# A change to a kernel

A Trainium2 kernel in Tile. Each change is traced through the code before it is run; then its result is given, and at the end why.

## The inputs

From the reference program:

~~~python
D_MODEL = 2048
BATCH = 1
SEQ = 512
DEPTH = 1
DEC_BATCH = 8
DEC_SEQ = 16
PAST_LEN = 256
CHUNK = 64
MIX_WIDTH = D_MODEL
CONV_WIDTH = MIX_WIDTH // 2
CONV_KERNEL = 31
CONV_STATE = CONV_KERNEL - 1
HG_WIDTH = MIX_WIDTH - CONV_WIDTH
HG_HEAD_DIM = 128
HG_HEADS = HG_WIDTH // HG_HEAD_DIM
HG_BLOCK = CHUNK // 4
D_FF = ((8 * D_MODEL + 767) // 768) * 256
IN_COLS = 2 * CONV_WIDTH + 4 * HG_WIDTH
SPLITS = [CONV_WIDTH, 2 * CONV_WIDTH, 2 * CONV_WIDTH + HG_WIDTH,
          2 * CONV_WIDTH + 2 * HG_WIDTH, 2 * CONV_WIDTH + 3 * HG_WIDTH]
ALPHA = (2.0 * DEPTH) ** 0.25
BETA = (8.0 * DEPTH) ** -0.25
LN_EPS = 1e-5
kernel_name = "hymba_conformer_hgrn2_stream_step"
_first_inputs = setup_inputs
_narrow_inputs = setup_inputs
~~~

The reference program's inputs, by name, type and shape:

~~~text
x_prompt: float32 [1, 512, 2048]
x_sample: float32 [8, 16, 2048]
cache_conv: float32 [1, 8, 30, 1024]
state_hgrn: float32 [1, 8, 8, 128, 128]
w_in: float32 [1, 2048, 6144]
b_in: float32 [1, 6144]
w_dw: float32 [1, 31, 1024]
b_dw: float32 [1, 1024]
conv_norm_g: float32 [1, 1024]
conv_norm_b: float32 [1, 1024]
hg_lower_bounds: float32 [2, 1024]
hg_norm_g: float32 [1, 128]
w_out: float32 [1, 2048, 2048]
ln1_g: float32 [1, 2048]
ln1_b: float32 [1, 2048]
w_gate: float32 [1, 2048, 5632]
w_up: float32 [1, 2048, 5632]
w_down: float32 [1, 5632, 2048]
ln2_g: float32 [1, 2048]
ln2_b: float32 [1, 2048]
~~~

## The kernel

This version passes the check below. Parts that the changes do not touch are left out, as marked.

~~~python
from collections import deque
from contextlib import ExitStack
import numpy as np
import concourse.bass as bass
import concourse.tile as tile
from concourse import mybir
from concourse._compat import with_exitstack
F32 = mybir.dt.float32
F32R = mybir.dt.float32r
U8 = mybir.dt.uint8
AF = mybir.ActivationFunctionType
ALU = mybir.AluOpType
AX = mybir.AxisListType
PSUM = bass.MemoryType.PSUM
P = 128
D = 2048
KD = D // P
NTOK = 640
TH = NTOK // 2
SEQ = 512
NB = 8
LB = 16
CW = 1024
CT = CW // P
TAPS = 31
HIST = TAPS - 1
HEADS = 8
DFF = 5632
FT = DFF // P
QUADS = FT // 2
PAIRS_OUT = KD // 2
DOWN = (1, 2, 6, 7, 4, 5, 3)
EARLY = 20
ALPHA = 2.0 ** 0.25
EPS = 1e-5
DEFER = 4
NORM_AT = 6
PRODUCTS = ((1, 2), (6, 7), (5, 3), (4,))
STORED = ((4,), (6, 7), (5, 3))
BUDGET = 2.5
PER_TRANSFER = 84
SHARE = 0.8
SPARE = 1.8
MIXERS = "c0 c1 h0 c2 h1 c3 c4 h2 c5 h3 c6 c7 h4 h5 h6 h7".split()
LEVELS = (2, 4, 8, 16, 32, 64)
C_BIN = 0
C_WDW = C_BIN + 48
C_BDW = C_WDW + CT * TAPS
C_CNG = C_BDW + CT
C_CNB = C_CNG + CT
C_LB = C_CNB + CT
C_NG = C_LB + 2 * HEADS
C_L1G = C_NG + 1
C_L1B = C_L1G + KD
C_L2G = C_L1B + KD
C_L2B = C_L2G + KD
NPAR = C_L2B + KD
M_ID = 0
M_ONES = M_ID + P
M_PAIRS = M_ONES + P
M_STREAM = M_PAIRS + P
NCON = M_STREAM + NB
@with_exitstack
def kernel_body(ctx, tc, xT, cacheT, s_in, w_in, w_out, w_last, w_gate, w_up, w_down,
                               params, consts, masks, yT, conv_p, hg_p, conv_s, hg_s):
    nc = tc.nc
    vec, act, pool, pe = nc.vector, nc.scalar, nc.gpsimd, nc.tensor
    cp = ctx.enter_context(tc.tile_pool(name="cp", bufs=1))
    wp = ctx.enter_context(tc.tile_pool(name="wp", bufs=3))
    xp = ctx.enter_context(tc.tile_pool(name="xp", bufs=1))
    tp = ctx.enter_context(tc.tile_pool(name="tp", bufs=4))
    sp = ctx.enter_context(tc.tile_pool(name="sp", bufs=2))
    dp = ctx.enter_context(tc.tile_pool(name="dp", bufs=1, space=bass.MemoryType.DRAM))
    pg = ctx.enter_context(tc.tile_pool(name="pg", bufs=2, space=PSUM))
    ph = ctx.enter_context(tc.tile_pool(name="ph", bufs=2, space=PSUM))
    def psg():
        return pg.tile([P, 2, 512], F32, tag="g", name="psg")
    def psd():
        return ph.tile([P, 2, 512], F32, tag="h", name="psd")
    def psh():
        return ph.tile([P, 1024], F32, tag="h", name="psh")
    def tmp(shape=(P, NTOK)):
        return tp.tile(list(shape), F32, tag="tmp", name="tmp")
    ctx.enter_context(tc.manual_schedule(engines={mybir.EngineType.PE, mybir.EngineType.DVE, mybir.EngineType.Activation}))
    mixer = ExitStack()
    hp = mixer.enter_context(tc.tile_pool(name="hp", bufs=1))
    par = cp.tile([P, NPAR], F32, name="par")
    con = cp.tile([P, NCON], F32, name="con")
    msk = cp.tile([P, len(LEVELS), P // 2], U8, name="msk")
    def col(i):
        return par[:, i:i + 1]
    ident = con[:, M_ID:M_ID + P]
    ones = con[:, M_ONES:M_ONES + P]
    pairs = con[:, M_PAIRS:M_PAIRS + P]
    smask = con[:, M_STREAM:M_STREAM + NB]
    eps = cp.tile([P, 1], F32, name="eps")
    vec.memset(eps, EPS)
    warm = cp.tile([P, 1], F32, name="warm")
    def load_constants():
        nc.sync.dma_start(par, params)
        nc.sync.dma_start(con, consts)
        mraw = hp.tile([P, len(LEVELS), P // 2], F32, tag="s0", name="mraw")
        nc.sync.dma_start(mraw, masks)
        pool.tensor_copy(msk, mraw)
    lanes = []
    fillers = deque()
    credit = [0.0]
    def tick(budget=BUDGET):
        credit[0] = min(credit[0], 0.0) + budget
        for g in list(lanes):
            try:
                credit[0] -= next(g)
            except StopIteration:
                lanes.remove(g)
        for g in list(fillers):
            while credit[0] > 0:
                try:
                    cost = next(g)
                except StopIteration:
                    fillers.remove(g)
                    break
                if cost is None:
                    break
                credit[0] -= cost
    def fill():
        try:
            return next(fillers[0])
        except StopIteration:
            fillers.popleft()
            return 0.0
    def finish(g):
        for _ in g:
            pass
    def part(src, hi, lo, lows=None):
        act.copy(hi, src)
        low = lambda: vec.tensor_tensor(lo, src, hi.bitcast(F32), op=ALU.subtract)
        lows.append(low) if lows is not None else low()
    def columns(w, n=4):
        hi, lo = w
        return [(hi[:, P * q:P * (q + 1)], lo[:, P * q:P * (q + 1)]) for q in range(n)]
    feed = deque()
    sources = deque()
    ready = deque()
    lows = deque()
    rings = deque([wp] * 3)
    def take(ahead=None):
        if ahead is None:
            ahead = len(rings) - 1
        while (feed or sources) and len(ready) <= ahead:
            if not sources:
                sources.append(feed.popleft()())
            src = sources.popleft()
            n = src.shape[-1]
            hi, lo = (rings[0].tile([P, 512], F32R, tag=tag, name=tag, bufs=3 if rings[0] is wp else 1)[:, :n]
                      for tag in ("hi", "lo"))
# ... lines 156 to 163 left out
    def settle():
        while lows:
            lows.popleft()()
    def feed_weights(*srcs, offset=2500):
        raws = []
        def width(src):
            return src.shape[-1] * (src.shape[1] if len(src.shape) == 3 else 1)
        def raw():
            if not raws:
                with tc.high_priority(offset=offset):
                    t = wp.tile([P, 1024], F32, tag="raw", name="raw")
# ... lines 175 to 187 left out
    def split(kt, half, src, lows=None):
        t = xp.tile([P, 2, TH], F32R, tag=f"x{kt}_{half}", name="x")
        part(src, t[:, 0], t[:, 1], lows)
        return t[:, 0], t[:, 1]
    background = deque()
    since = [0]
    def mac(out, w, x, start, stop):
        since[0] += 3 * len(x)
        if since[0] >= PER_TRANSFER and background:
            since[0] = 0
            background.popleft()()
        for ps, (xh, xl) in zip(out, x):
            pe.matmul(ps, w[0], xh, start=start, stop=False)
            pe.matmul(ps, w[0], xl, start=False, stop=False)
        for ps, (xh, xl) in zip(out, x):
            pe.matmul(ps, w[1], xh, start=False, stop=stop)
    def gemm(xs, out, done, each=None):
        for u in range(4):
            ws = take()
            for q in range(4):
                kt = 4 * u + q
                mac(out, ws[q], xs[kt], kt == 0, kt == KD - 1)
            tick()
            settle()
            if u == 3:
                credit[0] -= done() or 0.0
            if each:
                each(u)
    xs = {}
    def load_x(kt):
        t = tmp()
        with tc.high_priority(offset=5000):
            nc.sync.dma_start(t, xT[:, kt])
        xs[kt] = [split(kt, h, t[:, TH * h:TH * (h + 1)]) for h in range(2)]
    def first_pair(outs):
        load_x(0)
        for u in range(4):
            ws = []
            for i, out in enumerate(outs):
                ws.append(take(0 if u == 0 else 1 if u < 3 else None))
                if u == 0 and i == 0:
                    continue
                for kt in range(4 * u, 4 * u + 4):
                    if kt + 1 < KD and kt + 1 not in xs:
                        load_x(kt + 1)
                    for j in range(2) if u == 0 else (i,):
                        mac(outs[j], ws[j][kt % 4], xs[kt], kt == 0, kt == KD - 1)
            if u == 1:
                load_constants()
# ... lines 237 to 239 left out
    lbt = cp.tile([P, 5 * HEADS], F32, name="lbt")
    lm, e0, e1, lb, oml = (lbt[:, HEADS * i:HEADS * (i + 1)] for i in range(5))
    def lower_bounds():
        l0, l1 = par[:, C_LB:C_LB + HEADS], par[:, C_LB + HEADS:C_LB + 2 * HEADS]
        vec.tensor_tensor(lm, l0, l1, op=ALU.max)
        vec.tensor_tensor(e0, l0, lm, op=ALU.subtract)
        vec.tensor_tensor(e1, l1, lm, op=ALU.subtract)
        act.activation(e0, e0, AF.Exp)
        act.activation(e1, e1, AF.Exp)
        vec.tensor_tensor(e1, e0, e1, op=ALU.add)
        vec.reciprocal(e1, e1)
        vec.tensor_tensor(lb, e0, e1, op=ALU.mult)
        vec.tensor_scalar(oml, lb, -1.0, 1.0, op0=ALU.mult, op1=ALU.add)
    def log_rsqrt(dst, v):
        act.activation(dst, v, AF.Ln)
        yield 0.0
        act.activation(dst, dst, AF.Exp, scale=-0.5)
    def newton(dst, v, scr):
        vec.tensor_tensor(scr, dst, dst, op=ALU.mult)
        vec.scalar_tensor_tensor(scr, scr, -0.5, v, op0=ALU.mult, op1=ALU.mult)
        vec.scalar_tensor_tensor(dst, scr, 1.5, dst, op0=ALU.add, op1=ALU.mult)
    def both(ps):
        return ps[:, :, :TH]
    def by_half(t):
        return t.rearrange("p (h n) -> p h n", h=2)
    HALF = QUADS * P
    s_d = {i: [dp.tile([P, HALF], F32, name=f"s{i}_{p}") for p in range(PAIRS_OUT)] for i in (5, 7, 6, 3)}
    def quarter_of(p, r, c):
        return w_down[2 * p + r, :, HALF * c:HALF * (c + 1)]
    def weight_sums():
        for terms in (lambda p: [(5, quarter_of(p, 1, 0), quarter_of(p, 1, 1)),
                                 (7, quarter_of(p, 0, 0), quarter_of(p, 1, 0))],
                      lambda p: [(6, s_d[5][p], quarter_of(p, 0, 0))],
                      lambda p: [(3, s_d[6][p], quarter_of(p, 0, 1))]):
            for p in range(PAIRS_OUT):
                for i, *two in terms(p):
                    for j in range(2):
                        out, x, y = (t[:, HALF // 2 * j:HALF // 2 * (j + 1)] for t in (s_d[i][p], *two))
                        background.append(lambda out=out, x=x, y=y: (act.dma_start(out, x),
                                                                     pool.dma_start(out, y, accum_op=ALU.add)))
    mixed = {}
    def new_mixed(i):
        if i % 2 == 0:
            mixed[i // 2, "pair"] = xp.tile([P, 2, NTOK], F32, tag=f"mx{i // 2}", name="mx")
        mixed[i] = mixed[i // 2, "pair"][:, i % 2]
        return mixed[i]
    def conv_tile(c):
        pb = psg()
        pa = psh().rearrange("p (h n) -> p h n", h=2) if c == 0 else psg()
        cv = new_mixed(c)
        u = hp.tile([P, HIST + SEQ], F32, tag="u", name="u", bufs=2)
        us = hp.tile([P, NB, HIST + LB], F32, tag="us", name="us", bufs=2)
        pool.memset(u[:, :HIST], 0.0)
        hist = tmp((P, NB, HIST))
        pool.dma_start(hist, cacheT[c])
        pool.tensor_copy(us[:, :, :HIST], hist)
        def streams(ap):
            return ap.rearrange("p (b l) -> p b l", b=NB)
        def gate():
            act.activation(by_half(cv), both(pb), AF.Sigmoid, bias=col(C_BIN + CT + c))
        def glu():
            for out, a, g in ((u[:, HIST:HIST + TH], pa[:, 0, :TH], cv[:, :TH]),
                              (u[:, HIST + TH:], pa[:, 1, :SEQ - TH], cv[:, TH:SEQ]),
                              (us[:, :, HIST:], streams(pa[:, 1, SEQ - TH:TH]), streams(cv[:, SEQ:]))):
                vec.scalar_tensor_tensor(out, a, col(C_BIN + c), g, op0=ALU.add, op1=ALU.mult)
            st = tmp((P, HIST * (NB + 1)))
            pool.tensor_copy(st[:, :HIST], u[:, SEQ:])
            pool.tensor_copy(streams(st[:, HIST:]), us[:, :, LB:])
            pool.dma_start(conv_p[c], st[:, :HIST])
            pool.dma_start(conv_s[c], st[:, HIST:])
            fillers.append(conv_taps(c, u, us))
            return 1.0
        oa, ob = [pa[:, 0, :TH], pa[:, 1, :TH]], [pb[:, 0, :TH], pb[:, 1, :TH]]
        if c == 0:
            first_pair([oa, ob])
            gate()
            glu()
        else:
            gemm(xs, ob, gate)
            gemm(xs, oa, glu)
    taps_done = [0]
    def conv_taps(c, u, us):
        cv = mixed[c]
        yp, ys = cv[:, :SEQ], cv[:, SEQ:].rearrange("p (b l) -> p b l", b=NB)
        w0 = C_WDW + c * TAPS
        for j in range(TAPS):
            for y, x in ((yp, u[:, j:j + SEQ]), (ys, us[:, :, j:j + LB])):
                if j == 0:
                    vec.tensor_scalar(y, x, col(w0), col(C_BDW + c), op0=ALU.mult, op1=ALU.add)
                else:
                    vec.scalar_tensor_tensor(y, x, col(w0 + j), y, op0=ALU.mult, op1=ALU.add)
            yield 0.93
        conv_sum(c)
        taps_done[0] += 1
        yield 0.7
    csum = sp.tile([P, NTOK], F32, tag="sums", name="csum")
    def conv_sum(c):
        if c == 1:
            vec.tensor_tensor(csum, mixed[0], mixed[1], op=ALU.add)
        elif c > 1:
            vec.tensor_tensor(csum, csum, mixed[c], op=ALU.add)
    def mean_of(t, out, n):
        for i in range(0, n, TH):
            j = i // TH
            pe.matmul(out[:, 512 * j:512 * j + TH], ones, t[:, i:i + TH], start=True, stop=True)
    def conv_norm():
        yield 0.0
        mean = psh()
        mean_of(csum, mean, NTOK)
        mv, *spare = [sp.tile([P, NTOK], F32, tag=tag, name="cn") for tag in ("xr", "xr", "sums")]
        act.activation(by_half(mv), by_half_ps(mean), AF.Copy, scale=float(D // CW))
        yield 0.0
        for c in range(CT + 2):
            if c < CT:
                vec.tensor_tensor(mixed[c], mixed[c], mv, op=ALU.subtract)
            if c == 2:
                vec.tensor_copy(csum, spare[0])
            elif c > 2:
                vec.tensor_tensor(csum, csum, spare[c % 2], op=ALU.add)
            if 0 < c <= CT:
                act.activation(spare[(c - 1) % 2], mixed[c - 1], AF.Square)
            yield 1.4
        var = psh()
        mean_of(csum, var, NTOK)
        rs, (v, sc) = csum, spare
        act.activation(by_half(v), by_half_ps(var), AF.Identity, bias=eps, scale=float(D // CW))
        yield from log_rsqrt(rs, v)
        yield 0.0
        newton(rs, v, sc)
        yield 2.2
        for c in range(CT + 2):
            if c < CT:
                vec.tensor_tensor(mixed[c], mixed[c], rs, op=ALU.mult)
            if c > 1:
                vec.tensor_tensor(mixed[c - 2], mixed[c - 2], spare[c % 2], op=ALU.mult)
            if 0 < c <= CT:
                for func, out in ((AF.Sigmoid, spare[(c - 1) % 2]), (AF.Identity, mixed[c - 1])):
                    act.activation(out, mixed[c - 1], func, bias=col(C_CNB + c - 1), scale=col(C_CNG + c - 1))
            yield 1.4
    def by_half_ps(ps):
        return ps.rearrange("p (h n) -> p h n", h=2)[:, :, :TH]
    qm = hp.tile([P, NB, P], F32, name="qm")
    pool.memset(qm, 0.0)
    def silu_from(ps, dst, bias):
        sg = tmp()
        act.activation(by_half(sg), both(ps), AF.Sigmoid, bias=bias)
        vec.scalar_tensor_tensor(by_half(dst), both(ps), bias, by_half(sg), op0=ALU.add, op1=ALU.mult)
    def wide(tag):
        return sp.tile([P, NTOK], F32, tag=tag, name=tag, bufs=1)
    def blk(t, c):
        return t[:, P * c:P * (c + 1)]
    def chunks(t, n):
        return t[:, :P * n].rearrange("p (c t) -> p c t", t=P)
    def transposed(src, dst=None):
        ps = psh()
        for c in range(5):
            pe.transpose(blk(ps, c), blk(src, c), ident)
        if dst is not None:
            act.copy(dst, ps[:, :NTOK])
        return ps
    def head(h, each=None):
        nt = 2 * CT + h
        f, k, q, late = wide("a0"), wide("a1"), wide("a2"), {}
        def out():
            ps = psg()
            return ps, [ps[:, 0, :TH], ps[:, 1, :TH]]
        def forget():
            sf = tmp()
            act.activation(by_half(sf), both(pf), AF.Sigmoid, bias=col(C_BIN + nt + HEADS))
            vec.tensor_scalar(f, sf, oml[:, h:h + 1], lb[:, h:h + 1], op0=ALU.mult, op1=ALU.add)
            vec.tensor_scalar(k, f, -1.0, 1.0, op0=ALU.mult, op1=ALU.add)
            return 0.8
        def query():
            silu_from(pq, q, col(C_BIN + nt))
            lanes.append(recurrence(h, f, k, q, late))
            return 0.8
        def value():
            late["v"] = wide("a4")
            act.activation(by_half(late["v"]), both(pi), AF.Identity, bias=col(C_BIN + nt + 2 * HEADS))
        def output_gate():
            late["g"] = wide("a7")
            silu_from(pgt, late["g"], col(C_BIN + nt + 3 * HEADS))
            return 0.8
        pf, o = out()
        gemm(xs, o, forget)
        pq, o = out()
        gemm(xs, o, query)
        pi, o = out()
        gemm(xs, o, value)
        pgt, o = out()
        gemm(xs, o, output_gate, each)
    def recurrence(h, f, k, q, late):
        s0 = hp.tile([P, NB, P], F32, tag="s0", name="s0")
        pool.dma_start(s0, s_in[:, h].rearrange("b k v -> k b v"))
        a = wide("a3")
        def upper(t, c, m):
            return blk(t, c).rearrange("p (b two m) -> p b two m", two=2, m=m)[:, :, 1]
        ps = psh()
        for c in range(5):
            even = blk(q, c).rearrange("p (b two) -> p b two", two=2)[:, :, 0]
            pe.matmul(blk(ps, c)[:, :P // 2], blk(k, c), even, start=True, stop=True)
        fv, kv, qv = (t.rearrange("p (b two) -> p b two", two=2) for t in (f, k, q))
        vec.tensor_tensor(kv[:, :, 0:1], kv[:, :, 0:1], fv[:, :, 1:2], op=ALU.mult)
        yield -0.5
        for c in range(5):
            odd = blk(q, c).rearrange("p (b two) -> p b two", two=2)[:, :, 1]
            pe.matmul(blk(ps, c)[:, P // 2:], blk(k, c), odd, start=True, stop=True)
        by_pair = a.rearrange("p (c b two) -> p c two b", two=2, b=P // 2)
        for two in range(2):
            vec.tensor_tensor(by_pair[:, :, two], chunks(ps, 5)[:, :, P // 2 * two:P // 2 * (two + 1)],
                              pairs[:, P // 2 * two:P // 2 * (two + 1)].unsqueeze(1).to_broadcast([P, 5, P // 2]),
                              op=ALU.mult)
        tt = hp.tile([P, NTOK], F32, tag="tt", name="tt")
        t = tt[:, :NTOK // 2]
        vec.tensor_tensor(t.unsqueeze(2), fv[:, :, 0:1], fv[:, :, 1:2], op=ALU.mult)
        vec.tensor_tensor(qv[:, :, 0:1], qv[:, :, 0:1], fv[:, :, 0:1], op=ALU.mult)
        vec.tensor_tensor(qv[:, :, 1:2], qv[:, :, 1:2], t.unsqueeze(2), op=ALU.mult)
        off = NTOK // 2
        yield 0.9
        vt, kt = wide("a6"), wide("a5")
        for i, m in enumerate(LEVELS):
            if m == 16:
                transposed(late["v"], vt)
            nblk = 5 if m < LB else 4
            n = P * nblk
            ps = psh()
            for c in range(nblk):
                pe.matmul(ps[:, P // 2 * c:P // 2 * (c + 1)], blk(k, c), upper(q, c, m), start=True, stop=True)
            by_block = {"m": m, "b": P // (2 * m)}
            vec.copy_predicated(
                a[:, :n].rearrange("p (c b two m) -> p c b two m", two=2, **by_block)[:, :, :, 1],
                msk[:, i].rearrange("p (b m) -> p b m", m=m).unsqueeze(1).to_broadcast([P, nblk, P // (2 * m), m]),
                ps[:, :n // 2].rearrange("p (c b m) -> p c b m", **by_block))
            nb = n // (2 * m)
            tv = t[:, :2 * nb].rearrange("p (b two) -> p b two", two=2)
            kv = k[:, :n].rearrange("p (b two m) -> p b two m", two=2, m=m)[:, :, 0]
            qv = q[:, :n].rearrange("p (b two m) -> p b two m", two=2, m=m)[:, :, 1]
            vec.tensor_tensor(kv, kv, tv[:, :, 1:2].to_broadcast([P, nb, m]), op=ALU.mult)
            vec.tensor_tensor(qv, qv, tv[:, :, 0:1].to_broadcast([P, nb, m]), op=ALU.mult)
            t2 = tt[:, off:off + nb]
            off += nb
            vec.tensor_tensor(t2.unsqueeze(2), tv[:, :, 0:1], tv[:, :, 1:2], op=ALU.mult)
            if m == 8:
                t16 = t2
                pool.tensor_copy(stream_blocks(qm), q[:, SEQ:].rearrange("p (b l) -> p b l", b=NB))
            t = t2
            yield 0.3
        t128 = t
        vms = []
        for g in range(2):
            vm = tmp((P, 4, P))
            vec.tensor_tensor(vm, blk(vt, 4).unsqueeze(1).to_broadcast([P, 4, P]),
                               smask[:, 4 * g:4 * g + 4].unsqueeze(2).to_broadcast([P, 4, P]), op=ALU.mult)
            vms.append(vm)
        transposed(k, kt)
        yield -0.5
        pk, pks = psh(), psh()
        for c in range(4):
            pe.matmul(blk(pk, c), blk(kt, c), blk(vt, c), start=True, stop=True)
        st = hp.tile([P, 4, P], F32, tag="st", name="st")
        vec.tensor_copy(st[:, 0], blk(pk, 0))
        for c in range(1, 4):
            vec.scalar_tensor_tensor(st[:, c], st[:, c - 1], t128[:, c:c + 1], blk(pk, c),
                                     op0=ALU.mult, op1=ALU.add)
        pool.dma_start(hg_p[h], st[:, 3])
        for g in range(2):
            pe.matmul(pks[:, 512 * g:512 * (g + 1)], blk(kt, 4), vms[g], start=True, stop=True)
        yield -1.4
        po = psh()
        for c in range(5):
            pe.matmul(blk(po, c), blk(a, c), blk(vt, c), start=True, stop=c == 0)
            if 0 < c < 4:
                pe.matmul(blk(po, c), blk(q, c), st[:, c - 1], start=False, stop=True)
        for b in range(NB):
            pe.matmul(blk(po, 4), qm[:, b], s0[:, b], start=False, stop=b == NB - 1)
        for b in range(NB):
            vec.scalar_tensor_tensor(s0[:, b], s0[:, b], t16[:, 32 + b:33 + b], blk(pks, b),
                                     op0=ALU.mult, op1=ALU.add)
        pool.dma_start(hg_s[:, h].rearrange("b k v -> k b v"), s0)
        sq = tmp()
        act.activation(sq, po[:, :NTOK], AF.Square)
        yield -1.5
        sm = hp.tile([P, 3, 5], F32, tag="sm", name="sm", bufs=2)
        ms, rs, sc = sm[:, 0], sm[:, 1], sm[:, 2]
        vec.tensor_reduce(ms, chunks(sq, 5), AX.X, ALU.add)
        vec.tensor_scalar(ms, ms, 1.0 / P, EPS, op0=ALU.mult, op1=ALU.add)
        act.activation(rs, ms, AF.Sqrt)
        yield 0.8
        vec.reciprocal(rs, rs)
        newton(rs, ms, sc)
        on = tmp()
        vec.tensor_tensor(chunks(on, 5), chunks(po, 5), rs.unsqueeze(2).to_broadcast([P, 5, P]), op=ALU.mult)
        yield 1.2
        pt = transposed(on)
        mx = new_mixed(CT + h)
        vec.scalar_tensor_tensor(mx, pt[:, :NTOK], col(C_NG), late["g"], op0=ALU.mult, op1=ALU.mult)
        yield 0.3
    def stream_blocks(t):
        base = t[:, 0, :LB]
        return bass.AP(base.tensor, base.offset, [list(base.ap[0]), [P + LB, NB], [1, LB]])
    ms = {kt: [None, None] for kt in range(KD)}
    def split_mixed(kt, h):
        ms[kt][h] = split(kt, h, mixed[kt][:, TH * h:TH * (h + 1)])
    def split_early(u):
        for kt in range(4 * u, min(4 * u + 4, KD - 1)):
            split_mixed(kt, 0)
        if u == 0:
            raw = wp.tile([P, 1024], F32, tag="raw", name="raw")
            nc.sync.dma_start(raw[:, :DEFER * P], w_last)
            last_w.extend(hp.tile([P, HIST + SEQ], F32R, tag="u", name="wl", bufs=2) for _ in range(2))
            part(raw[:, :DEFER * P], *(t[:, :DEFER * P] for t in last_w))
    last_w = []
    def split_second():
        for kt in range(KD - 1):
            split_mixed(kt, 1)
            yield 0.8
    for u in range(4):
        feed_weights(*(w_in[n][:, u // 2, 512 * (u % 2):512 * (u % 2 + 1)] for n in (0, CT)), offset=5000)
    for job in MIXERS[1:]:
        i = int(job[1])
        tiles = (CT + i, i) if job[0] == "c" else [2 * CT + HEADS * g + i for g in (1, 0, 2, 3)]
        for n in tiles:
            for u in range(2):
                feed_weights(w_in[n][:, u])
    for h in range(2):
        for n in range(KD):
            for u in range(2):
                feed_weights(w_out[n][:, u, :1024 - P * (u == 1 and h == 0 and n < DEFER)])
    products = [((w_gate, w_up)[i % 2][i // 2], i < EARLY) for i in range(2 * QUADS)]
    for wq, _ in products[:EARLY]:
        for s in range(2):
            feed_weights(wq[s, 0, :, :512], wq[s, 1, :, :512])
    conv_tile(0)
    weight_sums()
    for job in MIXERS[1:]:
        i = int(job[1])
        if job[0] == "h":
            if i == NORM_AT:
                while fillers:
                    fill()
                lanes.append(conv_norm())
            head(i, split_early if i == HEADS - 1 else None)
            continue
        while taps_done[0] < i - 1:
            fill()
        conv_tile(i)
    fillers.append(split_second())
    res = {}
    hs = {kt: [None, None] for kt in range(KD)}
    def half(t, h):
        return t[:, TH * h:TH * (h + 1)]
    def res_pair(p, h):
        return res[p][:, :, TH * h:TH * (h + 1)]
    def pair_tmp():
        return tmp((P, 2, TH))
    def accumulate(sums, t, first):
        if first:
            vec.tensor_copy(sums, t)
        else:
            vec.tensor_tensor(sums, sums, t, op=ALU.add)
    def project(h, sums):
        pend = []
        if h == 0:
            wl = columns(last_w, DEFER)
        for p in range(KD // 2):
            ps = psg()
            xr = sp.tile([P, 2, TH], F32, tag="xr", name="xr")
            pool.dma_start(xr, xT[:, 2 * p:2 * p + 2, TH * h:TH * (h + 1)])
            wait = h == 0 and 2 * p < DEFER
            for j in range(2):
                kt = 0
                while kt < KD - wait:
                    for w in take():
                        mac([ps[:, j, :TH]], w, [ms[kt][h]], kt == 0, kt == KD - 1)
                        kt += 1
                    if kt in (8, KD - wait):
                        tick(SPARE)
                    settle()
            pend.append((p, ps, xr))
            if wait and 2 * p + 2 < DEFER:
                continue
            if wait:
                while lanes:
                    tick(SPARE)
                split_mixed(KD - 1, 0)
                split_mixed(KD - 1, 1)
                for p2, ps2, _ in pend:
                    for j in range(2):
                        mac([ps2[:, j, :TH]], wl[2 * p2 + j], [ms[KD - 1][h]], False, True)
                while fillers:
                    fill()
            for p2, ps2, xr2 in pend:
                if h == 0:
                    res[p2] = xp.tile([P, 2, NTOK], F32, tag=f"mx{p2}", name="res")
# ... lines 634 to 637 left out
    def mean_pair(sums, out):
        for j in range(2):
            pe.matmul(out, ones, sums[:, j], start=j == 0, stop=j == 1)
    def across(t):
        return t.unsqueeze(1).to_broadcast([P, 2, TH])
    h_d = [dp.tile([P, 2, NTOK], F32, name=f"h_d{p}") for p in range(KD // 2)]
    PAIRS = [0, 4, 1, 5, 2, 6, 3, 7]
    def norm1(h, sums):
# ... lines 646 to 672 left out
        def run(n=4):
            n = min(n, len(lows))
            for _ in range(n):
                lows.popleft()()
            return 0.45 * n
        def affine(p):
            r = res_pair(p, h)
            for j in range(2):
                n = 2 * p + j
                act.activation(r[:, j], r[:, j], AF.Identity, bias=col(C_L1B + n), scale=col(C_L1G + n))
                if h == 0 or n >= KD // 2:
                    hs[n][h] = split(n, h, r[:, j], lows)
            if h == 1:
                pool.dma_start(h_d[p], res[p])
        if h == 0:
# ... lines 688 to 694 left out
            affine(p)
        else:
            for i in range(0, KD // 2, 2):
                for p in PAIRS[i:i + 2]:
# ... lines 699 to 715 left out
    def pair_sums():
        return sp.tile([P, 2, TH], F32, tag="sums", name="sums")
    for h in range(2):
        sums = pair_sums()
# ... lines 720 to 722 left out
    gp = ctx.enter_context(tc.tile_pool(name="gp", bufs=5))
    rings.append(gp)
    KH = KD // 2
    b11, b21 = [hs[k][0] for k in range(KH)], [hs[KH + k][0] for k in range(KH)]
    t1, t2, t3, t4 = [], [], [], []
    def combine(k):
        lower, upper = res[k // 2][:, k % 2], res[k // 2 + KH // 2][:, k % 2]
        h11, h12, h21, h22 = half(lower, 0), half(lower, 1), half(upper, 0), half(upper, 1)
        ta, tb = pair_tmp(), pair_tmp()
        vec.tensor_tensor(ta[:, 0], h12, h11, op=ALU.subtract)
        vec.tensor_tensor(ta[:, 1], h22, ta[:, 0], op=ALU.subtract)
        vec.tensor_tensor(tb[:, 0], h22, h12, op=ALU.subtract)
        vec.tensor_tensor(tb[:, 1], ta[:, 1], h21, op=ALU.subtract)
        return ta, tb
    def combined(k, ta, tb, lows):
        m = xp.tile([P, 2, 2, TH], F32R, tag=f"mx{k // 2 + KH // 2 * (k % 2)}", name="t12")
        part(ta, m[:, 0], m[:, 1], lows)
        t1.append((m[:, 0, 0], m[:, 1, 0]))
        t2.append((m[:, 0, 1], m[:, 1, 1]))
        m = sp.tile([P, 2, TH], F32R, tag=f"a{k}", name="t3", bufs=1)
        part(tb[:, 0], m[:, 0], m[:, 1], lows)
        t3.append((m[:, 0], m[:, 1]))
        t4.append(split(k, 1, tb[:, 1], lows))
    later = deque()
    def follow(budget=SHARE):
        spent = 0.0
        while later and spent < budget:
            cost, f = later.popleft()
            f()
            spent += cost
        return spent
    between = deque()
    def product(out, x, s):
        while between and (cost := next(between[0], None)) != SHARE:
            if cost is None:
                between.popleft()
        for q, c in enumerate(take()):
            k = 4 * s + q
            mac([out], c, [x[k]], k == 0, k == KH - 1)
        settle()
        follow()
    def early(store):
        ps = psg()
# ... lines 766 to 771 left out
        def first():
            act.copy(t[:, 0], ps[:, 0, :TH])
        def second():
            vec.tensor_tensor(t[:, 1], t[:, 0], ps[:, 1, :TH], op=ALU.add)
            pool.dma_start(store, t)
        later.extend([(SHARE, first), (0.4, second)])
        tick()
    def feed_quad(wq, stored):
        for s in range(2):
            a, mixes = {}, {}
            def mix(x, y, op):
                t = gp.tile([P, 512], F32, tag="S", name="S")
                vec.tensor_tensor(t, x, y, op=op)
                return t
            def raw(name, s=s, a=a):
                if not a:
                    with tc.high_priority(offset=2500):
                        for i in range(2):
                            t = wp.tile([P, 1024], F32, tag="raw", name="raw")
                            nc.sync.dma_start(t, wq[s, i])
                            a[f"1{i + 1}"], a[f"2{i + 1}"] = t[:, :512], t[:, 512:]
                return a[name]
            def s1(name, mixes=mixes, raw=raw):
                mixes[1] = mix(raw("21"), raw("22"), ALU.add)
                return raw(name)
            def s2(mixes=mixes, raw=raw):
                mixes[2] = mix(mixes[1], raw("11"), ALU.subtract)
                return mixes[2]
            forms = {
# ... lines 801 to 805 left out
                3: lambda raw=raw, mixes=mixes: mix(raw("12"), mixes[2], ALU.subtract),
                4: (lambda s1=s1: s1("22")) if stored else lambda raw=raw: raw("22"),
            }
            for i in sum(STORED if stored else PRODUCTS, ()):
                feed.append(forms[i])
    banks = [psg, psd]
    def quad(stored, c11, c12, c21, c22, upper, lower):
        groups = PRODUCTS if stored is None else STORED
        bank = {}
        for group in groups:
# ... lines 816 to 821 left out
        def add(out, x, i, op=ALU.add):
            return 0.4, lambda: vec.tensor_tensor(out, x, bank[i], op=op)
        sums = {
            2: [(0.0, lambda: act.copy(p1, bank[1])), add(c11, p1, 2)],
            7: [add(u[:, 1], p1, 6), add(u2[:, 0], u[:, 1], 7)],
            3: [add(c22, u2[:, 0], 5), add(u2[:, 1], u[:, 1], 5), add(c12, u2[:, 1], 3), (0.7, upper)],
        }
        sums.setdefault(4 if stored is None else 7, []).append(add(c21, u2[:, 0], 4, ALU.subtract))
        if stored is not None:
            pool.dma_start(p1, stored[:, 0])
# ... lines 832 to 840 left out
    act_d = [dp.tile([P, 2, NTOK], F32, name=f"act_d{j}") for j in range(QUADS)]
    t1_d = [dp.tile([P, 2, TH], F32, name=f"t1_d{jj}") for jj in range(QUADS // 2)]
    t2_d = [dp.tile([P, 2, TH], F32, name=f"t2_d{jj}") for jj in range(QUADS // 2)]
    def swiglu(j):
        stored = early_d[2 * j:2 * j + 2] if 2 * j < EARLY else [None, None]
        g = [sp.tile([P, NTOK], F32, tag="xr", name="gu") for _ in range(2)]
        def silu(e):
            sg = tmp()
            act.activation(sg, g[e], AF.Sigmoid)
            later.append((0.7, lambda: vec.tensor_tensor(g[e], g[e], sg, op=ALU.mult)))
        quad(stored[0], half(g[0], 0), half(g[0], 1), half(g[1], 0), half(g[1], 1),
             lambda: silu(0), lambda: silu(1))
        v = [tmp() for _ in range(2)]
        def store(e):
            vec.tensor_tensor(g[e], g[e], v[e], op=ALU.mult)
            pool.dma_start(act_d[j][:, e], g[e])
# ... lines 857 to 868 left out
    def space(n):
        kind, k = spaces[n % len(spaces)]
        if kind == "a":
            return sp.tile([P, 2, TH], F32R, tag=f"a{k}", name="b", bufs=1)
        return xp.tile([P, 2, TH], F32R, tag=f"x{k}_{int(kind == 'y')}", name="b")
    def loads(i, jj):
        parts = {1: ("11",), 2: ("21",), "t1": ("12", "11"), 6: ("22", "t1"), 7: ("22", "12"), 4: ("t2", "21"),
                 5: ("t1",), 3: ("22",)}[i]
        if i == 1:
            tags = ["pre", "pre", "a4", "a5", "a6", "a7", "pre", "pre", "tmp", "tmp", "pre"][jj:jj + 1]
        elif i == "t1":
            tags = ["pre", "pre"]
        elif i == 3:
            tags = ["pre", "a4", "pre", "a5"][jj % 4:jj % 4 + 1]
        elif len(parts) == 1:
            tags = [("tmp", "pre")[jj % 4 < 2]]
        else:
            tags = [("pre", "pre"), ("tmp", "tmp"), ("tmp", "tmp")][jj % 3]
        out = []
        for tag, name in zip(tags, parts):
            if tag == "pre":
                t = gp.tile([P, 2, TH], F32, tag="pre", name="pre", bufs=2)
            elif tag == "xr":
                t = sp.tile([P, 2, TH], F32, tag="xr", name="pre2")
            elif tag[0] == "a":
                t = sp.tile([P, 2, TH], F32, tag=tag, name="pre1", bufs=1)
            else:
                t = pair_tmp()
            if name in ("t1", "t2"):
                src = (t1_d, t2_d)[name == "t2"][jj]
            else:
                src = half3(act_d[jj + QUADS // 2 * (int(name[0]) - 1)], int(name[1]) - 1)
            with tc.high_priority(offset=2500 if i == 1 else 0):
                pool.dma_start(t, src)
            out.append(t)
        return out
    def half3(t, h):
        return t[:, :, TH * h:TH * (h + 1)]
# ... lines 907 to 931 left out
    def first_sums(jj):
        got = loads("t1", jj)
        yield 0.0
        for _ in range(6):
            yield SHARE
        vec.tensor_tensor(got[0], got[0], got[1], op=ALU.subtract)
        yield 0.85
        pool.dma_start(t1_d[jj], got[0])
    def begin():
        if not fillers:
            fillers.append(prepare(DOWN[0]))
        fill()
    def down_weights(i, p, j, n):
        w = {1: lambda: quarter_of(p, 0, 0), 2: lambda: quarter_of(p, 0, 1), 4: lambda: quarter_of(p, 1, 1)}
        return (w[i]() if i in w else s_d[i][p])[:, P * j:P * (j + n)]
    def runs(i):
        if i == DOWN[0]:
            return [(range(q, q + 4), [(j, min(4, QUADS - j)) for j in range(0, QUADS, 4)]) for q in (0, 4)]
        return [((p,), [(j, min(8, QUADS - j)) for j in range(0, QUADS, 8)]) for p in range(PAIRS_OUT)]
    def feed_down(i):
        for group, turns in runs(i):
            for j, n in turns:
                step = 2 if n == 4 else 1
                for p in group[::step]:
                    feed_weights(*(down_weights(i, p + e, j, n) for e in range(step)))
    acts = []
    early_d = []
    after = []
# ... lines 960 to 963 left out
    for i in range(EARLY):
        early_d.append(dp.tile([P, 2, TH], F32, name=f"early{i}"))
# ... lines 966 to 972 left out
    def quarter(p, r, h):
        return res[p][:, r, TH * h:TH * (h + 1)]
    def down(i, done, between=None):
# ... lines 976 to 981 left out
        bank = {}
        for group, turns in runs(i):
# ... lines 984 to 989 left out
            for j0, n in turns:
                for p in group:
                    progress[1] = p
                    if i == DOWN[0] and j0 == 4 * (1 + p % 4):
                        res[p] = xp.tile([P, 2, NTOK], F32, tag=f"mx{p}", name="res")
                        act.dma_start(res[p], h_d[p])
                    j = j0
                    while j < j0 + n:
# ... lines 998 to 1005 left out
                        if between is not None and p == PAIRS_OUT - 1:
                            between.popleft()() if between else None
                    if j == QUADS:
                        for q in ([p] if len(group) == 1 else [p - 1, p] if p % 2 else []):
                            later.extend(done(q, bank[q]))
    def bank_pair():
        banks.reverse()
        return banks[0]()[:, :, :TH]
    def one_bank():
        return bank_pair()[:, 0]
    def add(out, x, i=ALU.add, cost=0.5):
        return cost, lambda: vec.tensor_tensor(out, out, x, op=i)
    def twice(x):
        return x.unsqueeze(1).to_broadcast([P, 2, TH])
    def lower(p):
        return res[p][:, 1].rearrange("p (h t) -> p h t", h=2)
    def done1(p, x):
        two = res[p].rearrange("p r (h t) -> p r h t", h=2)
        return [(0.85, lambda r=r, op=op: vec.scalar_tensor_tensor(two[:, r], two[:, r], ALPHA, twice(x),
                                                                   op0=ALU.mult, op1=op))
                for r, op in ((0, ALU.add), (1, ALU.subtract))]
    def done2(p, x):
        return [add(quarter(p, 0, 0), x)]
    def done6(p, x):
        return [add(lower(p), twice(x), cost=0.85), add(quarter(p, 0, 1), x, ALU.subtract)]
    def done7(p, x):
        return [add(lower(p), twice(x), ALU.subtract, cost=0.85)]
    sums0 = []
    def done4(p, x):
        if p == 0:
            sums0.append(sp.tile([P, 2, TH], F32, tag="xr", name="sums0"))
        return [add(quarter(p, 1, 0), x, ALU.subtract),
                (0.85, lambda: accumulate(sums0[0], res_pair(p, 0), p == 0))]
    first = []
    def done5(p, x):
        if p == 0:
            first.append(sp.tile([P, 2, TH], F32, tag="xr", name="first"))
        return [add(quarter(p, 1, 1), x), add(quarter(p, 0, 1), x, ALU.subtract),
                (0.5, lambda: accumulate(first[0][:, 0], quarter(p, 1, 1), p == 0))]
    def pivot():
        mean = one_bank()
        pe.matmul(mean, ones, first[0][:, 0], start=True, stop=True)
        m = first[0][:, 1]
        act.activation(m, mean, AF.Copy, scale=2.0)
        yield 0.0
        for p in range(PAIRS_OUT):
            r = res_pair(p, 1)
            vec.tensor_tensor(r, r, across(m), op=ALU.subtract)
            yield 0.85
# ... lines 1055 to 1077 left out
        yield from (None for _ in log_rsqrt(rs, v))
# ... lines 1079 to 1088 left out
    def norm2(stat, sums, squares):
# ... lines 1090 to 1094 left out
        def off(p):
            pair = bank_pair()
            for j in range(2):
                pe.matmul(pair[:, j], ident, res_pair(p, 1)[:, j], start=True, stop=False)
                pe.matmul(pair[:, j], ident, m, start=False, stop=True)
            centre[p] = pair
        theirs = deque(p for p in range(PAIRS_OUT) if p not in own)
        for _ in range(3):
            off(theirs.popleft())
        vec.tensor_tensor(v, stat[1], sq, op=ALU.subtract)
        vec.tensor_scalar(v, v, 0.0, EPS, op0=ALU.max, op1=ALU.add)
# ... lines 1106 to 1110 left out
        for p in range(PAIRS_OUT):
            r = res_pair(p, 1)
            if p in own:
                vec.tensor_tensor(r, r, across(rs), op=ALU.mult)
            else:
                vec.tensor_tensor(r, centre.pop(p), across(rs), op=ALU.mult)
                if theirs:
                    off(theirs.popleft())
            scaled(p, 1, vec if p in (5, 7) else None)
    def normed(p, h, eng, rs):
        r = res_pair(p, h)
        eng.tensor_tensor(r, r, across(rs), op=ALU.mult)
    def scaled(p, h, second=None):
        r = res_pair(p, h)
        for j in range(2):
            n = 2 * p + j
            g, b = col(C_L2G + n), col(C_L2B + n)
            if j and second is not None:
                second.tensor_scalar(r[:, j], r[:, j], g, b, op0=ALU.mult, op1=ALU.add)
            else:
                act.activation(r[:, j], r[:, j], AF.Identity, bias=b, scale=g)
        nc.sync.dma_start(yT[2 * p:2 * p + 2, :, TH * h:TH * (h + 1)].rearrange("n p t -> p n t"), r)
# ... lines 1133 to 1141 left out
    sums, squares = pair_sums(), pair_sums()
    stat = []
    def total(j, terms, start, stop):
        for i, t in enumerate(terms):
            pe.matmul(stat[0][j], ones, t, start=start and i == 0, stop=stop and i == len(terms) - 1)
    def square(out, x):
        return 0.0, lambda: act.activation(out, x, AF.Square)
    def done3(p, x):
        r = quarter(p, 0, 1)
        if p == PAIRS_OUT - 1:
            last.append((r, x))
            return []
        pair, sq = res_pair(p, 1), pair_tmp()
        return [add(r, x), square(sq, pair), (0.85, lambda: accumulate(sums, pair, p == 0)),
                (0.85, lambda: accumulate(squares, sq, p == 0))]
    last = []
    def most():
        r, sq = quarter(PAIRS_OUT - 1, 1, 1), tmp((P, TH))
        act.activation(warm, eps, AF.Ln)
        act.activation(sq, r, AF.Square)
        def sum_up():
            pair = bank_pair()
            stat.append([pair[:, 0], pair[:, 1]])
            for j, t, partial in ((0, r, sums), (1, sq, squares)):
                total(j, [partial[:, 0], partial[:, 1], t], True, False)
        return sum_up
    rest = []
    down(DOWN[-1], done3, deque([lambda: None, lambda: None, lambda: rest.append(most()),
                                 lambda: None, lambda: rest.pop()()]))
    assert not fillers and not lanes
    (r, x), sq = last[0], tmp((P, TH))
    vec.tensor_tensor(r, r, x, op=ALU.add)
    act.activation(sq, r, AF.Square)
    total(0, [r], False, True)
    total(1, [sq], False, True)
    norm2(stat[0], sums, squares)
def _layout(inp):
    f = lambda a: np.ascontiguousarray(a)
    x = np.concatenate([inp["x_prompt"].reshape(SEQ, D), inp["x_sample"].reshape(NB * LB, D)], axis=0)
    def tiles(w):
        n = w.shape[1] // P
        return f(w.reshape(2, 8, P, n, P).transpose(3, 2, 0, 1, 4).reshape(n, P, 2, 1024))
    def quads(w):
        return f(w.reshape(2, 2, 4, P, QUADS, 2, P).transpose(4, 1, 0, 3, 5, 2, 6).reshape(QUADS, 2, 2, P, 1024))
    def cols(v):
        return v.reshape(-1, P).T
# ... lines 1188 to 1196 left out
    for j in range(2):
        t = 2 * np.arange(P // 2) + j
        con[t, M_PAIRS + P // 2 * j + t // 2] = 1.0
        con[t - j, M_PAIRS + P // 2 * j + t // 2] = 1.0
    con[i, M_STREAM + i // LB] = 1.0
    msk = np.zeros((P, len(LEVELS), P // 2), np.float32)
    for j, m in enumerate(LEVELS):
        t = i.reshape(-1, 2, m)[:, 1].reshape(1, -1)
        msk[:, j] = (i[:, None] // (2 * m) == t // (2 * m)) & ((i[:, None] // m) % 2 == 0)
    return {
        "xT": f(x.reshape(NTOK, KD, P).transpose(2, 1, 0)),
        "cacheT": f(inp["cache_conv"][0].reshape(NB, HIST, CT, P).transpose(2, 3, 0, 1)),
        "s_in": f(inp["state_hgrn"][0]),
        "w_in": tiles(inp["w_in"][0]),
# ... lines 1211 to 1216 left out
        "consts": con,
        "masks": msk,
    }
_OUTS = [("yT", (KD, P, NTOK)), ("conv_p", (CT, P, HIST)), ("hg_p", (HEADS, P, P)),
         ("conv_s", (CT, P, NB * HIST)), ("hg_s", (NB, HEADS, P, P))]
def kernel(**inputs):
    import concourse.bacc as bacc
    from concourse.bass_utils import run_bass_kernel_spmd
    arrays = _layout({k: np.asarray(v) for k, v in inputs.items()})
    nc = bacc.Bacc("TRN2", target_bir_lowering=False, num_devices=1)
    args = [nc.dram_tensor(n, a.shape, mybir.dt.from_np(a.dtype), kind="ExternalInput").ap()
            for n, a in arrays.items()]
    args += [nc.dram_tensor("o_" + n, s, F32, kind="ExternalOutput").ap() for n, s in _OUTS]
# ... lines 1230 to 1234 left out
    return (np.ascontiguousarray(y[:SEQ]).reshape(1, SEQ, D),
            np.ascontiguousarray(y[SEQ:]).reshape(NB, LB, D),
            np.ascontiguousarray(cvp.reshape(CW, HIST).T).reshape(1, 1, HIST, CW),
            np.ascontiguousarray(hgp).reshape(1, 1, HEADS, P, P),
            np.ascontiguousarray(cvs.reshape(CW, NB, HIST).transpose(1, 2, 0)).reshape(1, NB, HIST, CW),
            np.ascontiguousarray(hgs).reshape(1, NB, HEADS, P, P))
~~~

## The check

Each version is built for the chip and then run in the instruction-level simulator with its race detector on. The run must end, and the outputs must be finite and agree with the reference within bounds. A version can fail by a data race, a semaphore race, a deadlock, NaN or inf, wrong values, a read of memory that it has not written, or a refusal by the build. The simulator fills memory that was never written with NaN and refuses most reads of bytes that still belong to an earlier tile. Tile gives a tile its slot at its first write; tiles of one tag take their slots in the order in which the code first writes them, while other ready work may be reordered; a deadlock over slots is found when the kernel is built. The race detector takes semaphore waits and drains, with what follows from them, as order. Queue order serves between TensorE's matmuls and transposes, except in the row-tile case below; on another engine it does not order a compute instruction's write after an earlier compute instruction's read, whatever the distance. It also counts as data races, when nothing orders them, two engines on one PSUM bank and 32-partition quadrant, reads included; two matmuls from different row tiles of one tiling mode into one bank and quadrant; and two Pool instructions in which different Q7 cores both read or both write the same 16 partitions, the cores being counted from each operand's start partition. A wait on an engine's compute instruction covers its earlier compute instructions. Most reads of SBUF or PSUM bytes last written under another tensor's name are refused, padding included.

## Change 1, to the kernel above

~~~diff
--- before.py
+++ after.py
@@ -42,6 +42,7 @@
 SHARE = 0.8
 SPARE = 1.8
 MIXERS = "c0 c1 h0 c2 h1 c3 c4 h2 c5 h3 c6 c7 h4 h5 h6 h7".split()
+STRIP = 2 * LB
 LEVELS = (2, 4, 8, 16, 32, 64)
 C_BIN = 0
 C_WDW = C_BIN + 48
@@ -380,6 +381,9 @@
         return ps.rearrange("p (h n) -> p h n", h=2)[:, :, :TH]
     qm = hp.tile([P, NB, P], F32, name="qm")
     pool.memset(qm, 0.0)
+    turn = hp.tile([P, NB // 2], F32, name="turn")
+    def strip(g):
+        return slice(STRIP * g, STRIP * (g + 1))
     def silu_from(ps, dst, bias):
         sg = tmp()
         act.activation(by_half(sg), both(ps), AF.Sigmoid, bias=bias)
@@ -463,13 +467,16 @@
             nblk = 5 if m < LB else 4
             n = P * nblk
             ps = psh()
+            rows = m if 2 * m == P else P
             for c in range(nblk):
-                pe.matmul(ps[:, P // 2 * c:P // 2 * (c + 1)], blk(k, c), upper(q, c, m), start=True, stop=True)
+                pe.matmul(ps[:rows, P // 2 * c:P // 2 * (c + 1)], blk(k, c)[:, :rows], upper(q, c, m),
+                          start=True, stop=True)
             by_block = {"m": m, "b": P // (2 * m)}
             vec.copy_predicated(
-                a[:, :n].rearrange("p (c b two m) -> p c b two m", two=2, **by_block)[:, :, :, 1],
-                msk[:, i].rearrange("p (b m) -> p b m", m=m).unsqueeze(1).to_broadcast([P, nblk, P // (2 * m), m]),
-                ps[:, :n // 2].rearrange("p (c b m) -> p c b m", **by_block))
+                a[:rows, :n].rearrange("p (c b two m) -> p c b two m", two=2, **by_block)[:, :, :, 1],
+                msk[:rows, i].rearrange("p (b m) -> p b m", m=m).unsqueeze(1)
+                .to_broadcast([rows, nblk, P // (2 * m), m]),
+                ps[:rows, :n // 2].rearrange("p (c b m) -> p c b m", **by_block))
             nb = n // (2 * m)
             tv = t[:, :2 * nb].rearrange("p (b two) -> p b two", two=2)
             kv = k[:, :n].rearrange("p (b two m) -> p b two m", two=2, m=m)[:, :, 0]
@@ -485,12 +492,11 @@
             t = t2
             yield 0.3
         t128 = t
-        vms = []
-        for g in range(2):
-            vm = tmp((P, 4, P))
-            vec.tensor_tensor(vm, blk(vt, 4).unsqueeze(1).to_broadcast([P, 4, P]),
-                               smask[:, 4 * g:4 * g + 4].unsqueeze(2).to_broadcast([P, 4, P]), op=ALU.mult)
-            vms.append(vm)
+        if h == 0:
+            vec.tensor_tensor(turn, smask[:, :NB // 2], smask[:, NB // 2:], op=ALU.add)
+        vm = tmp((P, NB // 2, P))
+        vec.tensor_tensor(vm, blk(vt, 4).unsqueeze(1).to_broadcast([P, NB // 2, P]),
+                          turn.unsqueeze(2).to_broadcast([P, NB // 2, P]), op=ALU.mult)
         transposed(k, kt)
         yield -0.5
         pk, pks = psh(), psh()
@@ -503,15 +509,18 @@
                                      op0=ALU.mult, op1=ALU.add)
         pool.dma_start(hg_p[h], st[:, 3])
         for g in range(2):
-            pe.matmul(pks[:, 512 * g:512 * (g + 1)], blk(kt, 4), vms[g], start=True, stop=True)
+            rows = slice(P // 2 * g, P // 2 * (g + 1))
+            pe.matmul(pks[:, 512 * g:512 * (g + 1)], blk(kt, 4)[rows], vm[rows], start=True, stop=True)
         yield -1.4
         po = psh()
         for c in range(5):
             pe.matmul(blk(po, c), blk(a, c), blk(vt, c), start=True, stop=c == 0)
             if 0 < c < 4:
                 pe.matmul(blk(po, c), blk(q, c), st[:, c - 1], start=False, stop=True)
-        for b in range(NB):
-            pe.matmul(blk(po, 4), qm[:, b], s0[:, b], start=False, stop=b == NB - 1)
+        for j in range(2):
+            for g in range(P // STRIP):
+                b = 2 * g + j
+                pe.matmul(blk(po, 4)[strip(g)], qm[:, b, strip(g)], s0[:, b], start=False, stop=j == 1)
         for b in range(NB):
             vec.scalar_tensor_tensor(s0[:, b], s0[:, b], t16[:, 32 + b:33 + b], blk(pks, b),
                                      op0=ALU.mult, op1=ALU.add)
~~~

### Trace

1. Hunks in order.
- Adds `STRIP = 32`.
- Adds tile `turn` [128, 4] fp32 in `hp` (bufs=1, own tag) and the helper `strip(g)`, partitions 32g..32g+32.
- Level loop: `rows` = 64 when m = 64, else 128; narrows the matmul output partitions, the columns of `blk(k, c)`, and the three operands of `copy_predicated` (`a`, `msk`, `ps`, tag "h").
- Replaces two `vm` tiles (tag "tmp") by one [128, 4, 128], masked by `turn`; `turn` is written at h == 0.
- `pks` matmuls contract over 64 partitions each, into `pks[:, 0:512]` and `pks[:, 512:1024]`.
- The eight `qm`/`s0` matmuls into `blk(po, 4)` write 32-partition strips, in a new order and with new `stop` flags.

2. Level loop, values. For m = 2..32, `rows = P` and the slices are whole, so nothing changes. For m = 64: nblk = 4, n = 512, `by_block` gives b = 1. The matmul for c = 0 writes `ps[:64, 0:64]`, for c = 3 `ps[:64, 192:256]`; lhsT is [128, 64], rhs `upper(q, c, 64)` is 64 columns. Are rows 64..127 needed? The printed mask is `(i // (2*m) == t // (2*m)) & ((i // m) % 2 == 0)`; with m = 64 the second term holds only for i < 64. The old predicated copy therefore wrote nothing on partitions 64..127, and `a` there keeps what earlier levels left. Same values.

3. Level loop, memory and legality. `copy_predicated` reads `ps[:64, :256]`, exactly the bytes the four matmuls write under this tile. `a[:64]`, `msk[:64]` and `ps[:64]` all start at partition 0, so the two SBUF operands share a start quadrant. The broadcast shape [64, 4, 1, 64] matches the view of `a[:64, :512]` at `two = 1`. All four matmuls read from partition 0 with K = 128: one row tile, ordered by the TensorE queue.

4. `turn`. Who writes it before the first read? `vec.tensor_tensor(turn, smask[:, :4], smask[:, 4:], op=ALU.add)` runs in `recurrence` for h = 0, directly before the `vm` line of the same generator step; `MIXERS` has h0 as the first head. All 128 × 4 elements are written. The read-after-write on VectorE, and the reads by heads 1..7, are ordinary tile dependencies on one tile. `con` is loaded by `load_constants` inside `first_pair`, in `conv_tile(0)`, ahead of any head. `con[i, M_STREAM + i // LB] = 1.0` gives `turn[p, j] = 1` for p // 16 = j or j + 4; the definition of `i` is left out, its use with `reshape(-1, 2, m)` against 64 mask columns fixes 128 entries. The sum is exact 0 or 1.

5. Space and slots. `turn` is 16 bytes per partition plus padding, a small growth; the total cannot be formed with pools partly left out. `vm` is 4 × 128 × 4 = 2048 bytes, as each old one, below the 2560 of a default `tmp`. The tag "tmp" (4 slots) now gets one allocation fewer per head, so fewer live tiles between this step and the `pks` matmuls. The removed block took with it only the second `vm` write and the wait of one matmul on it. Tile derives the release waits from the accessors.

6. `pks` values. g = 0: lhsT `blk(kt, 4)[0:64]` is [64 tokens, 128], rhs `vm[0:64]` is [64, 4, 128]. For token p < 64, stream p // 16 is 0..3, so block j of the output sums tokens of stream j: `blk(pks, j)`, j = 0..3. g = 1: tokens 64..127 have streams 4..7, `turn[p, j] = 1` for stream j + 4, and the output lands at column 512 + 128j, which is `blk(pks, 4 + j)`. The later read `blk(pks, b)` for b = 0..7 finds stream b. The dropped terms were products with zero.

7. `pks` banks. These two matmuls come from different row tiles (start partitions 0 and 64). Do they meet in one bank? `psh()` is [128, 1024] fp32, 4096 bytes, two banks of 2 KiB; columns 0..511 are the first, 512..1023 the second. Each output is one full bank with `start=True`. Different banks, so the row-tile rule is met. The Trainium skill's page "TensorE: Matmul & The Clock Gate" requires the row position to match the start partition of lhsT and rhs, at 0/32/64/96; both start at 64 for g = 1.

8. Neighbours of the g = 1 matmul on TensorE, since queue order does not serve across row tiles of one tiling mode in one bank and quadrant. Earlier writers of that physical bank belong to an earlier tile of tag "h"; it was read by ScalarE or VectorE before release, so the new write follows a semaphore wait. The next tile in the slot waits for the VectorE reads `blk(pks, b)`, b = 4..7, which wait on this matmul. The other new 64-row shape, g = 0, writes the first bank only, and the m = 64 level differs in columns, not in row tile. `pk` and `po` are other tiles, and live tiles share no bank.

9. `po` strips, values. `stream_blocks(qm)` uses step `P + LB`, so `qm[:, b]` holds q in columns 16b..16b+16 and the memset zero elsewhere. Strip g covers columns 32g..32g+32, streams 2g and 2g+1. Trips: j = 0 gives b = 0, 2, 4, 6 on strips 0..3; j = 1 gives b = 1, 3, 5, 7. For b = 5: g = 2, columns 64..96, nonzero at 80..96, output partitions 64..96. Each stream's nonzero columns lie in its strip, and the dropped columns added zeros.

10. `po` accumulation. `blk(po, 4)` is columns 512..639, in the second bank. The c = 4 matmul has `start=True, stop=False` over all 128 partitions; no other `start` falls in that bank before the strips, since c = 0..3 lie in the first. By the Trainium skill's page "PSUM — Partial Sum Buffer", that matmul sets the written-bits of its columns on all four quadrants, so each `start=False` strip adds; `last_mm` has no effect on the bits. Every strip ends with `stop=True` at j = 1.

11. `po` legality and conflicts. Each output starts at partition 0, 32, 64 or 96 with 32 partitions, the column-tile form the TensorE page lists, 4×4 packing included. lhsT and rhs start at partition 0 with K = 128: one row tile. Strips of one j hit different quadrants; strip g at j = 1 follows strip g at j = 0 and the c = 4 matmul, and matmuls complete in program order. `act.activation(sq, po[:, :NTOK], ...)` and the in-place update of `s0[:, b]` keep their dependencies on these matmuls.

12. Weighing. No step found a changed value, an unwritten read or a shared bank across row tiles. The riskiest new access is the row-tile matmul at partition 64, closed by `pks[:, 512 * g:512 * (g + 1)]`, one bank per g. Next comes the strip output at partition 96 accumulating into a group begun at full width, closed by `start=True, stop=c == 0` on `blk(po, 4)`. A build refusal of the tiled forms or over space remains a small possibility. The version is expected to pass.

Verdict before the run: it passes the check (chance of passing: 85 in 100).

### Result

The version passed the check. It also gave the right result on a Trainium2 chip.

## Why change 1 passed

A near version failed with a data race:

~~~text
PsumBankConflict: PSUM bank conflict (core 0): PE WRITE(psh_1570) and the earlier PE WRITE(psh_1570) both use PSUM bank 6, partitions 0-31, and nothing orders them: the earlier instruction is PE instruction #868 and engine PE is only synchronized with PE instructions through #839. PSUM collision: two Tensor Engine matmuls from different row tiles (stationary operands at SBUF partitions 0 and 32, tiling mode 32x128) write the same PSUM bank quadrant (partitions 0-127 and 0-127) without ordering. The PE array runs different row tiles of one tiling mode concurrently; on trn2 this is NRT error 1004 (PSUM_COLLISION) at 4 or more fp32 columns per matmul and silently wrong sums at 1-2 columns.
[cut]
~~~

From that version to this one:

~~~diff
--- before.py
+++ after.py
@@ -382,5 +382,5 @@
     qm = hp.tile([P, NB, P], F32, name="qm")
     pool.memset(qm, 0.0)
-    parity = hp.tile([P, 2], F32, name="parity")
+    turn = hp.tile([P, NB // 2], F32, name="turn")
     def strip(g):
         return slice(STRIP * g, STRIP * (g + 1))
@@ -494,8 +494,8 @@
         t128 = t
         if h == 0:
-            vec.tensor_reduce(parity, smask.rearrange("p (g two) -> p two g", two=2), AX.X, ALU.add)
-        vm = tmp((P, 2, P))
-        vec.tensor_tensor(vm, blk(vt, 4).unsqueeze(1).to_broadcast([P, 2, P]),
-                          parity.unsqueeze(2).to_broadcast([P, 2, P]), op=ALU.mult)
+            vec.tensor_tensor(turn, smask[:, :NB // 2], smask[:, NB // 2:], op=ALU.add)
+        vm = tmp((P, NB // 2, P))
+        vec.tensor_tensor(vm, blk(vt, 4).unsqueeze(1).to_broadcast([P, NB // 2, P]),
+                          turn.unsqueeze(2).to_broadcast([P, NB // 2, P]), op=ALU.mult)
         transposed(k, kt)
         yield -0.5
@@ -509,6 +509,7 @@
                                      op0=ALU.mult, op1=ALU.add)
         pool.dma_start(hg_p[h], st[:, 3])
-        for g in range(P // STRIP):
-            pe.matmul(pks[:, 256 * g:256 * (g + 1)], blk(kt, 4)[strip(g)], vm[strip(g)], start=True, stop=True)
+        for g in range(2):
+            rows = slice(P // 2 * g, P // 2 * (g + 1))
+            pe.matmul(pks[:, 512 * g:512 * (g + 1)], blk(kt, 4)[rows], vm[rows], start=True, stop=True)
         yield -1.4
         po = psh()
~~~

The exposed place is the pair of `pks` matmuls, which the change turns into row tiles starting at SBUF partitions 0 and 64. The deciding rule is in the message and in the Trainium skill's page "PSUM — Partial Sum Buffer": matmuls from different row tiles of one tiling mode must not write one bank and quadrant without ordering. The two agree. The check's rules add that TensorE queue order does not cover such a pair.

The line that keeps it right is `pks[:, 512 * g:512 * (g + 1)]`. `psh()` is 1024 fp32 columns, two banks of 512, so each g fills its own bank. `vm` has `NB // 2` blocks of 128 columns, which makes each output exactly 512 wide.

The near version wrote `pks[:, 256 * g:256 * (g + 1)]` from `blk(kt, 4)[strip(g)]`. There g = 0 (columns 0..255) and g = 1 (256..511) share the first bank on all 128 partitions. This fits the message: stationary operands at partitions 0 and 32, mode 32x128, bank 6, so the pair is likely these two. By the same count g = 2 and g = 3 share the second bank; the printed message does not show that.

The kernel before the change contracted over all 128 partitions, a single row tile.

The trace in hindsight. Step 7 decided it: it counted two banks in `psh()` and gave each row tile its own, the exact place where the near version failed. Step 4 rested on the left-out definition of `i` and said so. Step 5 formed no space total. Step 8 took the slot-release waits from Tile's behaviour rather than from a printed line. The result settles the doubts left in step 12: the build accepts the 64-row matmuls, the 32-partition strip outputs and the added tile. The chip run gave right values with the strips accumulating into `blk(po, 4)`.

To carry over. When a change slices a matmul's operands by partition into row tiles, convert each output's column range to PSUM banks (512 fp32 columns each) and check that no two row tiles of one tiling mode write the same bank and quadrant without ordering; disjoint columns inside one bank do not suffice.
